# First feed-forward block: the four all-token sums computed on GpSimd instead of VectorE, with new semaphores and adjusted counts

A Trainium2 kernel in raw Bass, reviewed for correctness before it was run.

## The reference

~~~python
import math
import jax, jax.numpy as jnp
from jax import lax
import numpy as np
D_MODEL = 1024
BATCH = 1
SEQ = 512
DEPTH = 2
HEAD_DIM = 64
N_DIFF = 4
DIFF_V = 2 * HEAD_DIM
N_FOX = 8
N_SB = 8
N_BRANCH = 3
D_FF = 2816
Q_BLOCK = 128
EPS = 1e-6
SUBLN_EPS = 1e-5
A_QK = N_DIFF * 2 * HEAD_DIM
W_A = N_DIFF * DIFF_V
W_B = N_FOX * HEAD_DIM
W_C = N_SB * HEAD_DIM
IN_SIZES = (A_QK, A_QK, W_A, W_B, W_B, W_B, N_FOX, W_C, W_C, W_C, N_BRANCH * D_MODEL)
N_IN = 9 * 512 + N_FOX + N_BRANCH * D_MODEL
kernel_name = "hybrid_diff_fox_stickbreak_macaron"
def _rmsnorm(x, g, eps=EPS):
    x32 = x.astype(jnp.float32)
    y = x32 * lax.rsqrt(jnp.mean(x32 * x32, axis=-1, keepdims=True) + eps)
    return (y * g.astype(jnp.float32)).astype(x.dtype)
def _swiglu(x, w1, w3, w2):
    return (jax.nn.silu(x @ w1) * (x @ w3)) @ w2
def _alibi_slopes(n_heads):
    return jnp.asarray([2.0 ** (-8.0 * (h + 1) / n_heads) for h in range(n_heads)], jnp.float32)
def _sweep(block_fn, seq):
    out = lax.map(block_fn, jnp.arange(seq // Q_BLOCK))
    nb, b, h, qb, e = out.shape
    return out.transpose(1, 0, 3, 2, 4).reshape(b, nb * qb, h * e)
def _diff_attention(q, k, v, lq1, lk1, lq2, lk2, subln_g, lam_init):
    b, s = q.shape[:2]
    q = q.reshape(b, s, N_DIFF, 2, HEAD_DIM)
    k = k.reshape(b, s, N_DIFF, 2, HEAD_DIM)
    v = v.reshape(b, s, N_DIFF, DIFF_V)
    f32 = jnp.float32
    lam = (jnp.exp(jnp.sum(lq1.astype(f32) * lk1.astype(f32)))
           - jnp.exp(jnp.sum(lq2.astype(f32) * lk2.astype(f32))) + lam_init)
    slopes = _alibi_slopes(N_DIFF)[:, None, None, None]
    scale = 1.0 / math.sqrt(HEAD_DIM)
    key_pos = jnp.arange(s)
    def block(i):
        qb = lax.dynamic_slice_in_dim(q, i * Q_BLOCK, Q_BLOCK, axis=1)
        dist = (i * Q_BLOCK + jnp.arange(Q_BLOCK))[:, None] - key_pos[None, :]
        logits = (jnp.einsum('bqhcd,bkhcd->bhcqk', qb, k).astype(f32) * scale
                  - slopes * dist.astype(f32))
        logits = jnp.where(dist >= 0, logits, -jnp.inf)
        p = jax.nn.softmax(logits, axis=-1)
        attn = p[:, :, 0] - lam * p[:, :, 1]
        return jnp.einsum('bhqk,bkhe->bhqe', attn.astype(v.dtype), v)
    o = _sweep(block, s).reshape(b, s, N_DIFF, DIFF_V)
    o = _rmsnorm(o, subln_g, SUBLN_EPS) * (1.0 - lam_init)
    return o.reshape(b, s, W_A)
def _forgetting_attention(q, k, v, f_logit, f_bias):
    b, s = q.shape[:2]
    q = q.reshape(b, s, N_FOX, HEAD_DIM)
    k = k.reshape(b, s, N_FOX, HEAD_DIM)
    v = v.reshape(b, s, N_FOX, HEAD_DIM)
    f32 = jnp.float32
    log_f = jax.nn.log_sigmoid(f_logit.astype(f32) + f_bias.astype(f32))
    c = jnp.cumsum(log_f, axis=1).transpose(0, 2, 1)
    scale = 1.0 / math.sqrt(HEAD_DIM)
    key_pos = jnp.arange(s)
    def block(i):
        qb = lax.dynamic_slice_in_dim(q, i * Q_BLOCK, Q_BLOCK, axis=1)
        cq = lax.dynamic_slice_in_dim(c, i * Q_BLOCK, Q_BLOCK, axis=2)
        dist = (i * Q_BLOCK + jnp.arange(Q_BLOCK))[:, None] - key_pos[None, :]
        logits = (jnp.einsum('bqhd,bkhd->bhqk', qb, k).astype(f32) * scale
                  + cq[..., :, None] - c[..., None, :])
        logits = jnp.where(dist >= 0, logits, -jnp.inf)
        p = jax.nn.softmax(logits, axis=-1)
        return jnp.einsum('bhqk,bkhe->bhqe', p.astype(v.dtype), v)
    return _sweep(block, s)
def _stick_breaking_attention(q, k, v):
    b, s = q.shape[:2]
    q = q.reshape(b, s, N_SB, HEAD_DIM)
    k = k.reshape(b, s, N_SB, HEAD_DIM)
    v = v.reshape(b, s, N_SB, HEAD_DIM)
    f32 = jnp.float32
    scale = 1.0 / math.sqrt(HEAD_DIM)
    key_pos = jnp.arange(s)
    def block(i):
        qb = lax.dynamic_slice_in_dim(q, i * Q_BLOCK, Q_BLOCK, axis=1)
        dist = (i * Q_BLOCK + jnp.arange(Q_BLOCK))[:, None] - key_pos[None, :]
        strict = dist > 0
        z = jnp.einsum('bqhd,bkhd->bhqk', qb, k).astype(f32) * scale
        log_keep = jnp.where(strict, jax.nn.log_sigmoid(-z), 0.0)
        later = lax.cumsum(log_keep, axis=3, reverse=True) - log_keep
        w = jnp.where(strict, jnp.exp(jax.nn.log_sigmoid(z) + later), 0.0)
        return jnp.einsum('bhqk,bkhe->bhqe', w.astype(v.dtype), v)
    return _sweep(block, s)
def setup_inputs(seed: int = 0) -> dict:
    key = jax.random.key(seed)
    ks = jax.random.split(key, 24)
    f32 = jnp.float32
    def nrm(k, shape, fan_in):
        return jax.random.normal(k, shape, f32) * fan_in ** -0.5
    def gain(k, shape):
        return 1.0 + 0.05 * jax.random.normal(k, shape, f32)
    return {
        "x": jax.random.normal(ks[0], (BATCH, SEQ, D_MODEL), f32),
        "ffn1_norm": gain(ks[1], (DEPTH, D_MODEL)),
        "ffn1_w1": nrm(ks[2], (DEPTH, D_MODEL, D_FF), D_MODEL),
        "ffn1_w3": nrm(ks[3], (DEPTH, D_MODEL, D_FF), D_MODEL),
        "ffn1_w2": nrm(ks[4], (DEPTH, D_FF, D_MODEL), D_FF),
        "mix_norm": gain(ks[5], (DEPTH, D_MODEL)),
        "w_in": nrm(ks[6], (DEPTH, D_MODEL, N_IN), D_MODEL),
        "forget_bias": jax.random.uniform(ks[7], (DEPTH, N_FOX), f32, 1.0, 4.0),
        "diff_lq1": 0.1 * jax.random.normal(ks[8], (DEPTH, HEAD_DIM), f32),
        "diff_lk1": 0.1 * jax.random.normal(ks[9], (DEPTH, HEAD_DIM), f32),
        "diff_lq2": 0.1 * jax.random.normal(ks[10], (DEPTH, HEAD_DIM), f32),
        "diff_lk2": 0.1 * jax.random.normal(ks[11], (DEPTH, HEAD_DIM), f32),
        "diff_subln": gain(ks[12], (DEPTH, DIFF_V)),
        "proj_a": nrm(ks[13], (DEPTH, W_A, D_MODEL), W_A),
        "proj_b": nrm(ks[14], (DEPTH, W_B, D_MODEL), W_B),
        "proj_c": nrm(ks[15], (DEPTH, W_C, D_MODEL), W_C),
        "w_out": nrm(ks[16], (DEPTH, D_MODEL, D_MODEL), D_MODEL),
        "ffn2_norm": gain(ks[17], (DEPTH, D_MODEL)),
        "ffn2_w1": nrm(ks[18], (DEPTH, D_MODEL, D_FF), D_MODEL),
        "ffn2_w3": nrm(ks[19], (DEPTH, D_MODEL, D_FF), D_MODEL),
        "ffn2_w2": nrm(ks[20], (DEPTH, D_FF, D_MODEL), D_FF),
        "final_norm": gain(ks[21], (D_MODEL,)),
    }
def reference(x, ffn1_norm, ffn1_w1, ffn1_w3, ffn1_w2, mix_norm, w_in, forget_bias,
              diff_lq1, diff_lk1, diff_lq2, diff_lk2, diff_subln, proj_a, proj_b, proj_c,
              w_out, ffn2_norm, ffn2_w1, ffn2_w3, ffn2_w2, final_norm):
    split_idx = np.cumsum(IN_SIZES)[:-1].tolist()
    h = x
    b, s, _ = x.shape
    for l in range(DEPTH):
        h = h + 0.5 * _swiglu(_rmsnorm(h, ffn1_norm[l]), ffn1_w1[l], ffn1_w3[l], ffn1_w2[l])
        u = _rmsnorm(h, mix_norm[l])
        z = u @ w_in[l]
        (a_q, a_k, a_v, b_q, b_k, b_v, b_f, c_q, c_k, c_v, g) = jnp.split(z, split_idx, axis=-1)
        lam_init = 0.8 - 0.6 * math.exp(-0.3 * l)
        o_a = _diff_attention(a_q, a_k, a_v, diff_lq1[l], diff_lk1[l], diff_lq2[l],
                              diff_lk2[l], diff_subln[l], lam_init)
        o_b = _forgetting_attention(b_q, b_k, b_v, b_f, forget_bias[l])
        o_c = _stick_breaking_attention(c_q, c_k, c_v)
        gates = jax.nn.sigmoid(g.reshape(b, s, N_BRANCH, D_MODEL))
        m = (gates[:, :, 0] * (o_a @ proj_a[l])
             + gates[:, :, 1] * (o_b @ proj_b[l])
             + gates[:, :, 2] * (o_c @ proj_c[l]))
        h = h + m @ w_out[l]
        h = h + 0.5 * _swiglu(_rmsnorm(h, ffn2_norm[l]), ffn2_w1[l], ffn2_w3[l], ffn2_w2[l])
    return _rmsnorm(h, final_norm)
_drawn_inputs = setup_inputs
def setup_inputs(seed=0):
    import zlib
    import numpy as np
    out = dict(_drawn_inputs(seed))
    spreads = {}
    factors = {'diff_lq1': 3.531, 'diff_lk2': 3.203}
    for name, (base, spread) in spreads.items():
        noise = np.random.default_rng([zlib.crc32(name.encode()), seed]).standard_normal(out[name].shape)
        drawn = base * np.exp(spread * noise) if base else spread * noise
        out[name] = __import__('jax').numpy.asarray(drawn.astype(out[name].dtype))
    for name, factor in factors.items():
        out[name] = (out[name] * factor).astype(out[name].dtype)
    return out
~~~

## The kernel before

This version passed the check below.

Parts that the change does not touch are left out, as marked.

~~~python
from contextlib import ExitStack, contextmanager
import math
import numpy as np
import concourse.bass as bass
from concourse import mybir
F32 = mybir.dt.float32
F32R = mybir.dt.float32r
BF16 = mybir.dt.bfloat16
F16 = mybir.dt.float16
ACT = mybir.ActivationFunctionType
ALU = mybir.AluOpType
AX_X = mybir.AxisListType.X
P = 128
D_MODEL, SEQ, DEPTH, D_FF = 1024, 512, 2, 2816
HEAD = 64
N_DIFF, N_FOX, N_SB = 4, 8, 8
EPS, SUBLN_EPS = 1e-6, 1e-5
ND = D_MODEL // P
NF = D_FF // P
NQ = SEQ // P
NT = 4
SCALE = 1.0 / math.sqrt(HEAD)
LN_EXP = "natural_log_exp_and_others"
NEG = -1.0e30
FAR = 3.0e38
UNIT = 8
SLOTS = 3
QK_TILES = 18
RAWS = SLOTS + 1
UP_UNITS = 2 * NF
W2_UNITS = 3
DOWN_UNITS = W2_UNITS * ND
PAIR_UNITS = 2 * W2_UNITS
FFN_UNITS = UP_UNITS + DOWN_UNITS
HEAD_UNITS = 9
TAIL_UNITS = 9
MIXER_UNITS = HEAD_UNITS * NT + TAIL_UNITS * ND // 2 + ND
LAYER_UNITS = 2 * FFN_UNITS + MIXER_UNITS
N_UNITS = DEPTH * LAYER_UNITS
PLAIN = 3
HALF = SEQ // 2
PIECES = 7
assert UP_UNITS % RAWS == 0 and 2 * PLAIN % SLOTS == 0 and MIXER_UNITS % SLOTS == 2
Q_OFF = [P * (NQ * (NQ + 1) - (i + 1) * (i + 2)) // 2 for i in range(NQ)]
K_OFF = [P * (j * NQ - j * (j - 1) // 2) for j in range(NQ)]
TRI = P * NQ * (NQ + 1) // 2
PT_OFF, PT_SIZE = K_OFF, TRI
V_COLS = 3 * 2 * SEQ
GAINS = 3 * DEPTH + 1
P_GAIN = 0
P_SUBLN = P_GAIN + GAINS * ND
P_FB = P_SUBLN + DEPTH
P_WF = P_FB + DEPTH
P_LAM = P_WF + DEPTH * ND * N_FOX
P_END = P_LAM + 4 * DEPTH
C_IDENT, C_ONES, C_SEL = 0, P, 2 * P
C_MASK = C_SEL + N_FOX + N_DIFF
C_EPS = C_MASK + 4
C_END = C_EPS + 2
R_CAUSAL, R_BEFORE, R_ONES, ROUNDED = 0, 1, 2, 3
MASK_ZEROS = P + 2
TAIL_ORDER = (1, 2, 0)
LATE = tuple(range(PLAIN, NF, 2))
GROUPS = (LATE[:4], LATE[4:8])
PLAIN_DOWN = (0, 1, *range(2, NF - 2, 2), *LATE[8:-1], NF - 2, NF - 1)
N_PLAIN = len(PLAIN_DOWN)
FIRST_PLACE = 3 * UNIT // 4
LAST_SLOT = 3
LAST_PLACES = (6, 0, 1, 2, 3, 0, 1)
LAST_RIGHT = 2
LEFT_FIRST, LEFT_AHEAD = 4, 5
assert N_PLAIN + 2 * 4 == NF and 2 * N_PLAIN == 3 * UNIT + 4
LANDINGS = tuple(DEPTH * (2 * (UP_UNITS // RAWS + DOWN_UNITS // RAWS) + HEAD_UNITS * NT // SLOTS + TAIL_UNITS // SLOTS
                              + (TAIL_UNITS * (ND // 2 - 1) + RAWS - 1 - k) // RAWS + (ND + SLOTS - 1 - k) // SLOTS)
                 for k in range(SLOTS))
ALIBI_L, ALIBI_R = 4 * N_FOX, 5 * N_FOX
STORES = (0, 2, 4, 6, 8)
ROW_BANKS = (3, 0, 1, 5)
IDLE_PRODUCTS = 14
# ... lines 80 to 87 left out
class Counts:
    def __init__(self, eng, sems):
        self.eng = eng
        self.reg, self.more, self.base = {}, {}, {}
        for s in sems:
            self.reg[s] = eng.alloc_register(f"count_{len(self.reg)}_{eng.engine}".replace(".", "_"))
            eng.reg_mov(self.reg[s], 0)
            self.more[s], self.base[s] = 0, 0
    def value(self, sem, ahead=0):
        if self.base[sem] is None:
            self.base[sem] = self.eng.snap(self.reg[sem])
        return self.base[sem] + (self.more[sem] + ahead)
    def skip(self, sem, n=1):
        self.more[sem] += n
    def next(self, sem, n=1):
        self.more[sem] += n
        return self.value(sem)
    def peek(self, sem, n=1):
        return self.value(sem, n)
    def fold(self):
        for s, n in self.more.items():
            if n:
                self.eng.reg_add(self.reg[s], self.reg[s], n)
            self.more[s] = 0
            self.base[s] = None
    def read(self):
        for s in self.reg:
            self.base[s] = None
    @contextmanager
    def turns(self, first, last):
# ... lines 118 to 123 left out
def trunk(nc, x, stream, params, const, const_r, const_b, out):
    ctx = ExitStack()
    with ctx:
        def sb(name, cols, dt=F32):
            return ctx.enter_context(nc.sbuf_tensor(name, [P, cols], dt))
        def sb_two(name, cols):
            with nc.sbuf_tensor(name + "_whole", [P, cols], F32) as values:
                pass
            return values, sb(name, cols, F32R)
        O_HI, O_LO = 0, 3 * NT * SEQ
        QK = 2 * O_LO
        PT_HI = QK + QK_TILES * SEQ
        PT_LO = PT_HI + PT_SIZE
        AREA = PT_LO + PT_SIZE + 2 * P
        assert AREA >= NF * 2 * SEQ
        M_HI, M_LO, SPARE = QK, QK + ND * SEQ, QK + 2 * ND * SEQ
# ... lines 140 to 157 left out
        before_b, causal_w = masks[:, 0:NQ * P], masks[:, MASK_ZEROS:]
        par = sb("par", P_END)
        lam = sb("lam", 16)
        stat = sb("stat", 24)
# ... lines 162 to 189 left out
        FIRST, SECOND_LATE, BOTH_LATE = range(3)
# ... lines 191 to 194 left out
        ACROSS, TURNED, ALL = range(3)
        SUMS_AT = (NF - 1) * 2 * SEQ
        def token_sum(which, k, tail=False):
# ... lines 198 to 207 left out
            return parts
        def whole(which, k, tail=False):
            m = which * 4 + k
            at = 8 * 2 * SEQ + m * HALF
# ... lines 212 to 214 left out
        DIFF, SCALED, SECOND, OWN, LAST = range(5)
        DOWN = 2
# ... lines 217 to 222 left out
        def hidden_sum(which, k):
# ... lines 224 to 226 left out
            if which == DIFF:
                return v_area[:, at:at + HALF], v_area[:, 4 * HALF + at:4 * HALF + at + HALF]
            if which == OWN:
                return v_area[:, 8 * HALF + at:8 * HALF + at + HALF], u_lo[:, last_two:last_two + HALF]
            return u_hi[:, last_two:last_two + HALF], area[:, NF * 2 * SEQ + at:NF * 2 * SEQ + at + HALF]
        def hidden_sum_whole(which, k):
# ... lines 233 to 235 left out
            if which == DIFF:
                return v_area_whole[:, 4 * HALF + at:4 * HALF + at + HALF]
            if which == OWN:
                return u_lo_whole[:, last_two:last_two + HALF]
            return area_whole[:, NF * 2 * SEQ + at:NF * 2 * SEQ + at + HALF]
# ... lines 241 to 246 left out
        def banks(s):
            return 3 * s, 3 * s + 1, 3 * s + 2
        def h_half(d, right):
            return h[:, d * SEQ + right * HALF:d * SEQ + right * HALF + HALF]
        def piece(w, k):
# ... lines 252 to 261 left out
        def piece_source(n, units, tail=False):
            if n == 2:
                return third_place(tail)
            which, part = ((0, 0), (1, 0), None, (0, 1), (0, 0), (0, 1), (1, 1))[n]
            return raw_piece(units[which], part)
        TURNS = (3, 6, 0, 1, 2, 7, 4, 5)
# ... lines 268 to 287 left out
        acc_hi, acc_lo = (w[:, (PIECES - 1) * SEQ:PIECES * SEQ] for w in (w_hi, w_lo))
        forget_rest, key_sums = (v_area_whole[:, k * SEQ:(k + 1) * SEQ] for k in range(2))
        SQ = tile(5)
        def row_bank(a, b):
            return ROW_BANKS[a + 2 * b]
        def row_result(a, b):
            at = ND * HALF + (2 * a + b) * SEQ
            return scratch[:, at:at + SEQ]
        mean_log, row_rstd = stat[:, 0:2], stat[:, 2:4]
        def token_side(right):
            return slice(right * HALF, (right + 1) * HALF)
        o_sq_hi, o_sq_lo = val(0, 0), val(0, 1)
        ps = ctx.enter_context(nc.psum_tensor("ps", [P, 8, SEQ], F32))
        AUX, OB, SB0 = 2, 3, 4
        def slot(w, k, b=0):
            return w[:, (k * UNIT + b) * P:(k * UNIT + b + 1) * P]
        def sem(name):
            return ctx.enter_context(nc.semaphore(name))
        x_landed = [sem(f"x_landed{k}") for k in range(4)]
        warm_set = sem("warm_set")
        cst_landed = sem("cst_landed")
        par_landed = sem("par_landed")
        small_landed = sem("small_landed")
        const_set = sem("const_set")
        zeros_set = sem("zeros_set")
        landed = [sem(f"landed{k}") for k in range(RAWS)]
        sum_set = sem("sum_set")
        snap_set = sem("snap_set")
        w_hi_set = sem("w_hi_set")
        w_set = sem("w_set")
        unit_done = sem("unit_done")
        vec_done = sem("vec_done")
        act_done = sem("act_done")
        pads_set = sem("pads_set")
        h_set = sem("h_set")
        sq_set = sem("sq_set")
        acc_set = sem("acc_set")
        acc_hi_set = sem("acc_hi_set")
        acc_lo_set = sem("acc_lo_set")
        u_hi_set = sem("u_hi_set")
        u_set = sem("u_set")
        ms_set = sem("ms_set")
        rstd_set = sem("rstd_set")
        gate_in = sem("gate_in")
        gate_out = sem("gate_out")
        hid_set = sem("hid_set")
        g_hi_set = sem("g_hi_set")
        g_set = sem("g_set")
        g_part_set = sem("g_part_set")
        first_half_set = sem("first_half_set")
        lam_in = sem("lam_in")
        lam_mm = sem("lam_mm")
        lam_out = sem("lam_out")
        wf_hi_set = sem("wf_hi_set")
        wf_set = sem("wf_set")
# ... lines 343 to 471 left out
                base = layer * LAYER_UNITS
                up_loads(base, (0, 1, 2))
                down_loads(base + UP_UNITS)
                loads(base, FFN_UNITS, HEAD_UNITS * NT + TAIL_UNITS - SLOTS)
                tail_loads(base + (FFN_UNITS + HEAD_UNITS * NT + TAIL_UNITS))
                end = base + (FFN_UNITS + MIXER_UNITS)
                load_next(end + 2, 2)
                load_next(end, 0)
                load_next(end + 1, 1)
                up_loads(end, (2, 0, 1))
                down_loads(end + UP_UNITS, layer == DEPTH - 1)
            for first, end in zip(STORES, STORES[1:]):
                at = slice(first * HALF, end * HALF)
                sp.wait_ge(y_set, end)
                sp.dma_start(out[:, at], scratch[:, at]).then_inc(stored, 16)
            for a in range(2):
                for b in range(2):
                    sp.wait_ge(y_set if b else y_rows_set, ND + a + 1 if b else a + 1)
                    at = slice(ND * HALF + (2 * a + b) * SEQ, ND * HALF + (2 * a + b + 1) * SEQ)
                    sp.dma_start(out[:, at], row_result(a, b)).then_inc(stored, 16)
            sp.wait_ge(stored, 16 * (len(STORES) - 1 + 4))
            for k in range(SLOTS):
                sp.wait_ge(landed[k], 16 * LANDINGS[k])
        @block.gpsimd
        def _(pool):
            pool.memset(area[:, 0:SEQ].bitcast(F32), 0.0).then_inc(warm_set, 1)
            pool.memset(masks[:, P:MASK_ZEROS + (NQ - 1) * P], 0.0).then_inc(zeros_set, 1)
            for layer in range(DEPTH):
                pool.wait_ge(forget_mm, layer + 1)
                pool.memset(q_rest(2, 0)[half(1), :].bitcast(F32), 0.0).then_inc(pads_set, 1)
                pool.wait_ge(pads_set, 2 * layer + 1)
                pool.memset(q_rest(2, 1)[half(0), :].bitcast(F32), 0.0).then_inc(pads_set, 1)
        @block.tensor
        def _(pe):
            c = Counts(pe, [acc_lo_set, g_part_set, snap_set, w_set, u_set, acc_set, rstd_set, hid_set, g_set, h_set, wf_set, staged,
                            rows_set, qk_set, v_set, max_set, prob_set, pt_set, o_sq, o_rstd, o_norm,
                            o_whole_set, o_set, tail_read, m_set, pads_set])
            def three(dst, hi, lo, x_hi, x_lo, start, stop, **kw):
                pe.matmul(dst, hi, x_hi, start=start, stop=False, **kw)
                pe.matmul(dst, hi, x_lo, start=False, stop=False, **kw)
                return pe.matmul(dst, lo, x_hi, start=False, stop=stop, **kw)
            def u(k):
                return u_hi[:, k * SEQ:(k + 1) * SEQ], u_lo[:, k * SEQ:(k + 1) * SEQ]
            def u_unit(bank, k, part=(0, UNIT), first=False):
                if part[0] == 0:
                    pe.wait_ge(w_set, c.next(w_set))
                for b in range(*part):
                    if first:
                        pe.wait_ge(u_set, c.next(u_set))
                    last = three(ps[:, bank, :], slot(w_hi, k, b), slot(w_lo, k, b), *u(b),
                                 start=b == 0, stop=b == UNIT - 1)
                return last
            def whole_sum_of_squares():
                pe.wait_ge(acc_set, c.next(acc_set, ND))
                pe.matmul(ps[:, 7, :], ones, acc, start=True, stop=True).then_inc(ms_set, 1)
            def sum_of_squares():
# ... lines 528 to 530 left out
                pe.matmul(ps[:, 7, :], ones_r[:], acc_lo, start=False, stop=True).then_inc(ms_set, 1)
            def product(n, dst, x, start, at_place=None):
                pe.wait_ge(w_set, c.next(w_set))
                for k in range(4):
                    at = (n if at_place is None else at_place) * SEQ + k * P
                    last = three(dst, w_hi[:, at:at + P], w_lo[:, at:at + P], *x(k), start=start and k == 0,
                                 stop=k == 3, skip_group_check=True)
# ... lines 538 to 569 left out
            def down_pair(n):
# ... lines 571 to 589 left out
                pieces_set()
                product(2, sums, lambda k: hidden_sum(OWN, k), False, place(2))
                pieces_set()
                product(3, first[:, left], lambda k: hidden_half(1, k, 0), False, place(3))
# ... lines 594 to 597 left out
                pieces_set()
                product(6, second[:, left], lambda k: hidden_sum(LAST, k), False, place(6))
                pe.wait_ge(snap_set, c.next(snap_set))
                plain_down(LAST_SLOT, of, False)
# ... lines 602 to 607 left out
            def last_down_pair():
# ... lines 609 to 627 left out
                pe.wait_ge(snap_set, c.next(snap_set))
                product(2, sums, lambda k: hidden_sum(OWN, k), False, LAST_PLACES[2])
                product(3, first[:, left], lambda k: hidden_half(1, k, 0), False, LAST_PLACES[3])
                pe.wait_ge(snap_set, c.next(snap_set, 2))
                product(4, sums, lambda k: hidden_sum(SECOND, k), False, LAST_PLACES[4])
                c.skip(w_set)
                product(5, first[:, right], lambda k: hidden_half(1, k, 1), False, LAST_PLACES[5])
                product(6, second[:, left], lambda k: hidden_sum(LAST, k), False, LAST_PLACES[6])
                blocks = [(k, b) for k in (2, LAST_SLOT) for b in range(4 if k == LAST_SLOT else UNIT)]
                for k, b in blocks:
# ... lines 638 to 835 left out
            FIRST_BANKS = (0, 5, 6)
# ... lines 837 to 860 left out
            def branch_product(k0, b0, of, n, k):
# ... lines 862 to 869 left out
                if b == UNIT - 1 or k == NT - 1:
                    last.then_inc(unit_done if b == UNIT - 1 else proj_mm, 1)
            def branch_products(k0, b0, of, waits=None):
                for n in range(len(TAIL_ORDER)):
                    if waits:
# ... lines 875 to 929 left out
        def times(gain):
            return par[:, bass.ds(gain, 1)]
        wf_bank = area[:, PT_HI:PT_HI + ND * P]
        def neg_max(buf, i):
# ... lines 934 to 942 left out
        def wf_source(layer, k):
            at = P_WF + layer * (ND * N_FOX) + k * N_FOX
            return par[:, bass.ds(at, N_FOX)].unsqueeze(1).broadcast_to([P, HEAD // N_FOX, N_FOX])
        def wf_part(k, part):
            at = k * P + part * HEAD
# ... lines 948 to 960 left out
        def _(act):
            act.dma_start(par[:], params).then_inc(par_landed, 16)
            act.preload_act_table_set(LN_EXP)
            c = Counts(act, [acc_set, sum_set, *landed, unit_done, act_done, h_set, ms_set, gate_in, hid_set, forget_in,
                             staged, turned, score_set, max_set, probs_turned, o_mm, o_ms,
                             o_whole_set, o_norm, tail_read, m_mid])
            def hi(dst, src):
                return act.activation(dst, src, ACT.Copy)
            def split(k, after=1, raw=None, blocks=UNIT):
                raw = k if raw is None else raw
                if after:
                    act.wait_ge(unit_done, c.next(unit_done, after))
# ... lines 973 to 988 left out
                act.activation(u_lo_whole[:, bass.ds(at, n)], h[:, bass.ds(at, n)], ACT.Copy, scale=times(gain)
                               ).then_inc(gained_set, 1)
            def squares_hi():
                act.wait_ge(acc_set, c.next(acc_set, ND))
                hi(acc_hi, acc).then_inc(acc_hi_set, 1)
            def norm(first=False):
                if not first:
                    act.preload_act_table_set(LN_EXP)
                act.wait_ge(ms_set, c.next(ms_set))
                act.activation(rstd[:], ps[:, 7, :], ACT.Ln, bias=cst[:, C_EPS:C_EPS + 1],
                               scale=1.0 / D_MODEL).then_inc(act_done, 1)
                act.wait_ge(act_done, c.next(act_done))
                act.activation(rstd[:], rstd[:], ACT.Exp, scale=-0.5).then_inc(rstd_set, 1)
            def silu(t):
                act.wait_ge(gate_in, c.next(gate_in))
                act.activation(t, t, ACT.Silu).then_inc(gate_out, 1)
            def hidden_hi(at):
                act.wait_ge(hid_set, c.next(hid_set))
                hi(area[:, bass.ds(at, SEQ)], area_whole[:, bass.ds(at + SEQ, SEQ)]).then_inc(g_hi_set, 1)
            def scaled(k, gain, tail=False):
                act.activation(whole(SCALED, k, tail), h_half(k, 1), ACT.Copy, scale=times(gain)).then_inc(u_hi_set, 1)
            def across_hi(k, tail=False):
                act.wait_ge(sum_set, c.next(sum_set))
                hi(token_sum(ACROSS, k, tail)[0], whole(DIFF, k, tail)).then_inc(u_hi_set, 1)
            def turned_sum_hi(k, tail=False):
                act.wait_ge(sum_set, c.next(sum_set, 1 if k else 5))
                hi(token_sum(TURNED, k, tail)[0], whole(OWN, k, tail)).then_inc(u_hi_set, 1)
            def all_sum_hi(k, tail=False):
                act.wait_ge(sum_set, c.next(sum_set))
                hi(token_sum(ALL, k, tail)[0], whole(LAST, k, tail)).then_inc(u_hi_set, 1)
            def second_hi(k, tail=False):
                hi(token_half(k, 1)[0], whole(SECOND, k, tail)).then_inc(u_hi_set, 1)
            def product_done():
                act.wait_ge(unit_done, c.next(unit_done))
            def piece_hi(n, units, tail=False, at_place=None):
                if n == 0:
                    for k in units:
                        act.wait_ge(landed[k], c.next(landed[k], 16))
                elif n in (1, 2, 5):
                    act.wait_ge(sum_set, c.next(sum_set, 2 if n == 1 else 1))
                hi(piece(w_hi, n if at_place is None else at_place), piece_source(n, units, tail)).then_inc(w_hi_set, 1)
            def snap(s, n, of=None):
                to = (gate_half(s, 0), up_half(s, 0), gate_half(s, 1), up_half(s, 1))[n]
                act.activation(to, half_bank((of or banks(s))[2 if n == 1 else 0]), ACT.Copy).then_inc(snap_set, 1)
            def pair_hi(s, at, first=False, early=False):
                product_done()
                snap(s, 0)
                if first:
                    piece_hi(5, raws(1))
                    piece_hi(6, raws(1))
                piece_hi(0, raws(s))
                if not first:
                    silu(gate_tile(1 - s))
                product_done()
                snap(s, 1)
                product_done()
                snap(s, 2)
# ... lines 1046 to 1070 left out
            def last_pair_hi(s, at):
# ... lines 1072 to 1092 left out
                for k in range(4):
                    hidden_sum_hi(OWN, k)
            def down_hi(n, at, gain, final, to_mixer):
                s, last = n % 2, n == ND // 2 - 1
# ... lines 1097 to 1106 left out
                else:
                    for k in range(4):
                        hidden_sum_hi(LAST, k)
                product_done()
                down_piece(1)
# ... lines 1112 to 1144 left out
            def ffn(gain, final=False, first=False, to_mixer=False):
                own = gain - ND
                scaled(0, own)
                scaled(1, own + 1)
                scaled(2, own + 2)
                scaled(3, own + 3)
                if first:
                    c.skip(acc_set, ND)
                else:
                    squares_hi()
                if first:
                    split(0, raw=3)
                across_hi(0)
                across_hi(1)
                across_hi(2)
                across_hi(3)
                if not first:
                    split(0, raw=3)
                turned_sum_hi(0)
                turned_sum_hi(1)
                turned_sum_hi(2)
                turned_sum_hi(3)
                if first:
                    split(1, raw=0)
                norm(first)
                if first:
                    act.wait_ge(lam_mm, 1)
                    act.activation(lam[:, 4:8], ps[:, 6, 0:2 * DEPTH], ACT.Exp).then_inc(lam_out, 1)
                act.preload_act_table(ACT.Silu)
                all_sum_hi(0)
                silu(plain_tile(0))
                if not first:
                    split(1, raw=0)
                all_sum_hi(1)
                all_sum_hi(2)
                all_sum_hi(3)
                hidden_hi(0)
                split(2, raw=1)
                silu(plain_tile(1))
                product_done()
                piece_hi(0, raws(1))
                piece_hi(1, raws(1))
                hidden_hi(2 * SEQ)
                product_done()
                piece_hi(2, raws(1))
                piece_hi(3, raws(1))
                silu(plain_tile(2))
                product_done()
                piece_hi(4, raws(1))
                second_hi(0)
                second_hi(1)
                second_hi(2)
                second_hi(3)
                pair_hi(0, PLAIN * (2 * SEQ), first=True, early=first)
                with c.turns(0, (NF - PLAIN - 3) // 2) as i:
                    at = i * (4 * SEQ) + (PLAIN + 1) * (2 * SEQ)
                    pair_hi(1, at)
                    pair_hi(0, at + 2 * SEQ)
                pair_hi(1, (NF - 2) * (2 * SEQ))
                last_pair_hi(0, (NF - 1) * (2 * SEQ))
                c.fold()
                for n in range(ND // 2):
                    down_hi(n, 2 * n * SEQ, gain + 2 * n, final, to_mixer)
# ... lines 1208 to 1573 left out
        def _(dve):
# ... lines 1575 to 1579 left out
            def lo(dst, src, hi_part):
                return dve.tensor_tensor(dst, src, hi_part.bitcast(F32), ALU.subtract)
            def split(k, raw=None, blocks=UNIT):
                dve.wait_ge(w_hi_set, c.next(w_hi_set))
                at = slice(k * UNIT * P, (k * UNIT + blocks) * P)
# ... lines 1585 to 1633 left out
            def second(k, gain, tail=False):
                dve.scalar_tensor_tensor(whole(SECOND, k, tail), h_half(k + 4, 1), times(gain), whole(SCALED, k, tail),
                                         ALU.mult, ALU.add).then_inc(sum_set, 1)
                c.skip(sum_set)
            def turned_sum(k, gain, tail=False):
                dve.wait_ge(sum_set, c.peek(sum_set, -3))
                dve.scalar_tensor_tensor(whole(OWN, k, tail), h_half(k, 0), times(gain), whole(SECOND, k, tail),
                                         ALU.mult, ALU.subtract).then_inc(sum_set, 1)
                c.skip(sum_set)
            def all_sum(k, gain, tail=False):
                dve.wait_ge(sum_set, c.peek(sum_set, -3))
                dve.scalar_tensor_tensor(whole(LAST, k, tail), h_half(k + 4, 0), times(gain), whole(OWN, k, tail),
                                         ALU.mult, ALU.add).then_inc(sum_set, 1)
                c.skip(sum_set)
            def sum_lo(parts, which, k, tail=False):
                dve.wait_ge(u_hi_set, c.next(u_hi_set))
                lo(parts[1], whole(which, k, tail), parts[0]).then_inc(u_set, 1)
            def piece_lo(n, units, tail=False, at_place=None):
                dve.wait_ge(w_hi_set, c.next(w_hi_set))
                to = n if at_place is None else at_place
                lo(piece(w_lo, to), piece_source(n, units, tail), piece(w_hi, to)).then_inc(w_set, 1)
                c.skip(w_set)
            def first_sum(units):
                dve.wait_ge(w_set, c.value(w_set))
                r = raw_piece(units[0], 0)
                dve.tensor_tensor(r, raw_piece(units[1], 0), r, ALU.subtract).then_inc(sum_set, 1)
                c.skip(sum_set)
            def across_sum(units):
                dve.wait_ge(sum_set, c.value(sum_set))
                r = raw_piece(units[1], 0)
                dve.tensor_tensor(r, raw_piece(units[1], 1), r, ALU.subtract).then_inc(sum_set, 1)
# ... lines 1665 to 1669 left out
            def all_four(units, tail=False):
                dve.wait_ge(w_set, c.value(w_set))
                r = raw_piece(units[0], 1)
                dve.tensor_tensor(r, r, third_place(tail), ALU.add).then_inc(sum_set, 1)
# ... lines 1674 to 1687 left out
            def gate_norm(s):
                dve.wait_ge(vec_done, c.value(vec_done))
                dve.tensor_tensor(gate_tile(s), gate_tile(s), rstd[:], ALU.mult).then_inc(gate_in, 1)
            def hidden_first(s, at):
# ... lines 1692 to 1729 left out
            def hidden_own(k):
                dve.wait_ge(sum_set, c.peek(sum_set, -3))
                dve.tensor_tensor(hidden_sum_whole(OWN, k), hidden_whole(0, k, 0), hidden_sum_whole(SECOND, k),
                                  ALU.subtract).then_inc(sum_set, 1)
                c.skip(sum_set)
            def hidden_all(k):
                dve.wait_ge(sum_set, c.peek(sum_set, -3))
                dve.tensor_tensor(hidden_sum_whole(LAST, k), hidden_whole(1, k, 0), hidden_sum_whole(OWN, k), ALU.add
                                  ).then_inc(sum_set, 1)
                c.skip(sum_set)
# ... lines 1740 to 1768 left out
            def hidden_parts(which):
                dve.wait_ge(sum_set, c.value(sum_set))
                for k in range(4):
                    if which == FIRST:
# ... lines 1773 to 1791 left out
            def down_vec(n, at, gain, final, to_mixer):
# ... lines 1793 to 1811 left out
                if n == 0:
                    dve.wait_ge(g_hi_set, c.next(g_hi_set, 4))
                    for k in range(4):
                        hidden_sum_lo(OWN, k)
                down_piece(3)
                all_four(units, DOWN)
# ... lines 1818 to 1824 left out
                if n == 0:
# ... lines 1826 to 1828 left out
                    for k in range(4):
                        hidden_sum_lo(LAST, k)
                if not (final and last):
                    split(LAST_SLOT, 2 * s + 1, 4)
# ... lines 1833 to 1860 left out
            def lambdas():
                dve.wait_ge(lam_out, 1)
                for layer in range(DEPTH):
                    e = 4 + 2 * layer
                    value, weight = lam[:, layer:layer + 1], lam[:, 2 + layer:3 + layer]
                    dve.tensor_tensor(value, lam[:, e + 1:e + 2], lam[:, e:e + 1], ALU.subtract).then_inc(vec_done, 1)
                    dve.wait_ge(vec_done, c.next(vec_done))
                    dve.tensor_scalar(value, value, -lam_init(layer), None, ALU.add).then_inc(vec_done, 1)
                    dve.wait_ge(vec_done, c.next(vec_done))
                    dve.tensor_scalar(weight, par[:, P_SUBLN + layer:P_SUBLN + layer + 1], 1.0 - lam_init(layer), None,
                                      ALU.mult).then_inc(vec_done, 1)
                    dve.wait_ge(vec_done, c.next(vec_done))
            def last_products(n, at):
                dve.wait_ge(unit_done, c.next(unit_done))
                halved(at, down_banks(n % 2)[1])
            def ffn(gain, final=False, first=False, to_mixer=False):
                own = gain - ND
                across(0, own)
                across(1, own + 1)
                across(2, own + 2)
                across(3, own + 3)
                if first:
                    split(0, raw=3)
                second(0, own + 4)
                second(1, own + 5)
                second(2, own + 6)
                second(3, own + 7)
                if not first:
                    squares_lo()
                turned_sum(0, own)
                turned_sum(1, own + 1)
                turned_sum(2, own + 2)
                turned_sum(3, own + 3)
                if not first:
                    split(0, raw=3)
                sum_lo(token_sum(ACROSS, 0), DIFF, 0)
                sum_lo(token_sum(ACROSS, 1), DIFF, 1)
                sum_lo(token_sum(ACROSS, 2), DIFF, 2)
                sum_lo(token_sum(ACROSS, 3), DIFF, 3)
                all_sum(0, own + 4)
                all_sum(1, own + 5)
                all_sum(2, own + 6)
                all_sum(3, own + 7)
                if first:
                    split(1, raw=0)
                sum_lo(token_sum(TURNED, 0), OWN, 0)
                sum_lo(token_sum(TURNED, 1), OWN, 1)
                sum_lo(token_sum(TURNED, 2), OWN, 2)
                sum_lo(token_sum(TURNED, 3), OWN, 3)
                dve.wait_ge(rstd_set, c.next(rstd_set))
                plain_gate(0)
                sum_lo(token_sum(ALL, 0), LAST, 0)
                plain_up(0)
                if not first:
                    split(1, raw=0)
                sum_lo(token_sum(ALL, 1), LAST, 1)
                sum_lo(token_sum(ALL, 2), LAST, 2)
                sum_lo(token_sum(ALL, 3), LAST, 3)
                hidden_lo(0)
                plain_gate(1)
                split(2, raw=1)
                plain_up(1)
                piece_lo(0, raws(1))
                first_sum(raws(1))
                across_sum(raws(1))
                third_sum(raws(1))
                hidden_lo(2 * SEQ)
                piece_lo(1, raws(1))
                plain_gate(2)
                piece_lo(2, raws(1))
                piece_lo(3, raws(1))
                all_four(raws(1))
                plain_up(2)
# ... lines 1934 to 1952 left out
            def forget(layer):
# ... lines 1954 to 1966 left out
                dve.wait_ge(vec_done, c.next(vec_done))
                dve.tensor_scalar(y, y, par[:, bass.ds(layer + P_FB, 1)], None, ALU.add).then_inc(forget_in, 1)
                dve.wait_ge(forget_in, layer * 4 + 1)
                dve.tensor_scalar(neg, y, -1.0, 0.0, ALU.mult, ALU.max).then_inc(vec_done, 1)
# ... lines 1971 to 2013 left out
            def rows(head, branch, hd):
                o = half(1 - hd)
                dve.tensor_scalar(q_rest(branch, hd)[o, :], bias_l[o, :], cst[o, bass.ds(head + C_SEL, 1)], None,
                                  ALU.mult).then_inc(rows_set, 1)
            def block_max(buf, i):
# ... lines 2019 to 2022 left out
            def share_out(buf, i, done):
# ... lines 2024 to 2026 left out
                q = query_block(buf, i)
                dve.tensor_scalar(q, q, inverse(buf, i), None, ALU.mult).then_inc(done, 1)
                c.skip(done)
            def share_out_all(buf):
# ... lines 2031 to 2033 left out
                for i in range(NQ):
                    q = query_block(buf, i)
                    dve.tensor_scalar(q, q, inverse(buf, i), None, ALU.mult).then_inc(vec_done, 1)
                c.skip(vec_done, NQ)
            def differences(layer):
# ... lines 2039 to 2041 left out
                dve.wait_ge(vec_done, c.next(vec_done))
                dve.tensor_scalar(inverses(1), inverses(1), lam[:, bass.ds(layer, 1)], None, ALU.mult).then_inc(vec_done, 1)
                dve.wait_ge(vec_done, c.next(vec_done))
                for i in range(NQ):
# ... lines 2046 to 2206 left out
            def gate(k, d=1):
                dve.wait_ge(unit_done, c.next(unit_done))
                dve.tensor_tensor(first_gate(k, d), ps[:, k, :], rstd[:], ALU.mult).then_inc(tail_read, 1)
                c.skip(tail_read)
            def plain_mix(n, bank, d, before, done=None):
                m, part = tile(7 if d else 4), tile(5)
                if done:
# ... lines 2214 to 2238 left out
            def gates_vec(p, n, mixed):
# ... lines 2240 to 2245 left out
                else:
# ... lines 2247 to 2252 left out
                    gate_sums(p, 2)
            def pieces_vec(units, p=0, mixed=None):
                piece_lo(0, units, True)
                first_sum(units)
# ... lines 2257 to 2281 left out
            def products_vec(p, mixed):
# ... lines 2283 to 2317 left out
                mixed_lo(d + 1, 6, mixed)
            def pair_mix(bank, gates, done, n=0, mixes=None):
                m, part = tile(6), tile(7)
                dve.wait_ge(done, c.next(done))
# ... lines 2322 to 2410 left out
            dve.tensor_tensor(stat[:, 0:2 * DEPTH], par[:, P_LAM:P_LAM + 2 * DEPTH],
                              par[:, P_LAM + 2 * DEPTH:P_LAM + 4 * DEPTH], ALU.mult).then_inc(lam_in, 1)
            dve.wait_ge(x_landed[0], 16)
            u_part(0, P_GAIN)
# ... lines 2415 to 2528 left out
def small_params(a):
    p = np.zeros((P, P_END), np.float32)
    gains = []
    for n in range(DEPTH):
        gains += [a["ffn1_norm"][n], a["mix_norm"][n], a["ffn2_norm"][n]]
        p[:, P_SUBLN + n] = a["diff_subln"][n]
        p[:, P_FB + n] = np.tile(a["forget_bias"][n], P // N_FOX)
# ... lines 2536 to 2542 left out
def kernel(**inputs):
# ... lines 2544 to 2554 left out
    aps = [nc.dram_tensor(name, v.shape, F32, kind="ExternalInput").ap() for name, v in arrays.items()]
    out = nc.dram_tensor("out", (P, ND * SEQ), F32, kind="ExternalOutput").ap()
# ... lines 2557 to 2563 left out
~~~

## The change

At the start of the kernel VectorE is the busy engine and GpSimd is idle. For the first feed-forward block only, the change computes the four `whole(LAST, k)` sums on GpSimd, as a multiply by the norm gain followed by an add of `whole(OWN, k)`. ScalarE waits for each sum on `first_all_set`. VectorE advances `sum_set` by four without doing the work, so every later count of that semaphore stays as it was.

~~~diff
--- before.py
+++ after.py
@@ -311,8 +311,10 @@
         const_set = sem("const_set")
         zeros_set = sem("zeros_set")
         landed = [sem(f"landed{k}") for k in range(RAWS)]
         sum_set = sem("sum_set")
+        first_all_in = sem("first_all_in")
+        first_all_set = sem("first_all_set")
         snap_set = sem("snap_set")
         w_hi_set = sem("w_hi_set")
         w_set = sem("w_set")
         unit_done = sem("unit_done")
@@ -495,8 +497,14 @@
         @block.gpsimd
         def _(pool):
             pool.memset(area[:, 0:SEQ].bitcast(F32), 0.0).then_inc(warm_set, 1)
             pool.memset(masks[:, P:MASK_ZEROS + (NQ - 1) * P], 0.0).then_inc(zeros_set, 1)
+            for k in range(4):
+                pool.wait_ge(sum_set, 8 + k + 1)
+                pool.tensor_scalar(whole(LAST, k), h_half(k + 4, 0), par[:, P_GAIN + 4 + k:P_GAIN + 5 + k], None, ALU.mult
+                                   ).then_inc(first_all_in, 1)
+                pool.wait_ge(first_all_in, k + 1)
+                pool.tensor_tensor(whole(LAST, k), whole(LAST, k), whole(OWN, k), ALU.add).then_inc(first_all_set, 1)
             for layer in range(DEPTH):
                 pool.wait_ge(forget_mm, layer + 1)
                 pool.memset(q_rest(2, 0)[half(1), :].bitcast(F32), 0.0).then_inc(pads_set, 1)
                 pool.wait_ge(pads_set, 2 * layer + 1)
@@ -1012,10 +1020,12 @@
                 hi(token_sum(ACROSS, k, tail)[0], whole(DIFF, k, tail)).then_inc(u_hi_set, 1)
             def turned_sum_hi(k, tail=False):
                 act.wait_ge(sum_set, c.next(sum_set, 1 if k else 5))
                 hi(token_sum(TURNED, k, tail)[0], whole(OWN, k, tail)).then_inc(u_hi_set, 1)
-            def all_sum_hi(k, tail=False):
+            def all_sum_hi(k, tail=False, first=False):
                 act.wait_ge(sum_set, c.next(sum_set))
+                if first:
+                    act.wait_ge(first_all_set, k + 1)
                 hi(token_sum(ALL, k, tail)[0], whole(LAST, k, tail)).then_inc(u_hi_set, 1)
             def second_hi(k, tail=False):
                 hi(token_half(k, 1)[0], whole(SECOND, k, tail)).then_inc(u_hi_set, 1)
             def product_done():
@@ -1170,15 +1180,15 @@
                 if first:
                     act.wait_ge(lam_mm, 1)
                     act.activation(lam[:, 4:8], ps[:, 6, 0:2 * DEPTH], ACT.Exp).then_inc(lam_out, 1)
                 act.preload_act_table(ACT.Silu)
-                all_sum_hi(0)
+                all_sum_hi(0, first=first)
                 silu(plain_tile(0))
                 if not first:
                     split(1, raw=0)
-                all_sum_hi(1)
-                all_sum_hi(2)
-                all_sum_hi(3)
+                all_sum_hi(1, first=first)
+                all_sum_hi(2, first=first)
+                all_sum_hi(3, first=first)
                 hidden_hi(0)
                 split(2, raw=1)
                 silu(plain_tile(1))
                 product_done()
@@ -1896,14 +1906,18 @@
                 sum_lo(token_sum(ACROSS, 0), DIFF, 0)
                 sum_lo(token_sum(ACROSS, 1), DIFF, 1)
                 sum_lo(token_sum(ACROSS, 2), DIFF, 2)
                 sum_lo(token_sum(ACROSS, 3), DIFF, 3)
-                all_sum(0, own + 4)
-                all_sum(1, own + 5)
-                all_sum(2, own + 6)
-                all_sum(3, own + 7)
                 if first:
+                    dve.wait_ge(sum_set, c.value(sum_set))
+                    dve.sem_inc(sum_set, 4)
+                    c.skip(sum_set, 4)
                     split(1, raw=0)
+                else:
+                    all_sum(0, own + 4)
+                    all_sum(1, own + 5)
+                    all_sum(2, own + 6)
+                    all_sum(3, own + 7)
                 sum_lo(token_sum(TURNED, 0), OWN, 0)
                 sum_lo(token_sum(TURNED, 1), OWN, 1)
                 sum_lo(token_sum(TURNED, 2), OWN, 2)
                 sum_lo(token_sum(TURNED, 3), OWN, 3)
~~~

## The check

The check is the build for the chip, then a run in the instruction-level simulator with its race detector on. The run must end, and the outputs must be finite and agree with the reference within bounds. The ways it can end:

A. it passes
B. a data race: two accesses to the same memory (SBUF, PSUM or DRAM) that nothing orders, a PSUM bank conflict among them
C. a semaphore race: a wait that different increments can meet, or an increment or clear that is not ordered with a wait and can change what the wait sees
D. deadlock or hang: instructions wait on each other for ever, whether the build finds the cycle, the simulator stops, or the run times out
E. NaN or inf turns up in an output or on the way
F. wrong values: finite, but they differ from the reference by more than the check allows
G. a read of memory that was never written or still holds another tile's data, or an access out of bounds
H. the build refuses the kernel: no space, an operand or instruction that the hardware rules do not allow, or a check of the builder such as low-precision accumulation
I. the chip stops the program with an error

## The review, before the run

**Count of `sum_set` (least trusted place).** In the first block VectorE increments it in order: `across` 1 to 4, `second` 5 to 8, `turned_sum` 9 to 12. ScalarE agrees: `across_hi` takes 1 to 4, and `turned_sum_hi(0)` jumps by 5 to 9.
- GpSimd waits `8 + k + 1`, that is 9 to 12, so step k follows `turned_sum(k)`. The removed `all_sum(k)` waited for the same value, `c.peek(sum_set, -3)`.
- VectorE then runs `wait_ge(sum_set, 12)`, `sem_inc(sum_set, 4)` and `skip(..., 4)`. The wait matters because a sequencer increment could otherwise overtake engine increments still in flight.
- With the wait, 13 to 16 can come only from `sem_inc`, and the next increment, in `first_sum`, makes 17 in program order. `all_sum_hi` consumes 13 to 16, so both engines' counters leave the block as before.
- What remains is whether the builder accepts `sem_inc` with a step of 4. No shown line uses it elsewhere.

**GpSimd inputs.** GpSimd waits on neither `x_landed` nor `par_landed`.
- Before `turned_sum(0)`, VectorE has run all four `second` calls. These read `h_half(k + 4, 1)` and gains, so VectorE is already ordered after those loads, and the `sum_set` wait carries that order to GpSimd.
- This assumes that one x load brings both token halves of a block. The four `x_landed` semaphores and `u_part(0, ...)` following `x_landed[0]` fit that.
- The gain column is `P_GAIN + 4 + k`. The old one was `own + 4 + k` with `own = gain - ND`, which is `P_GAIN` in the first block.

**The two GpSimd steps.** The add reads what the multiply wrote. The Trainium skill, GPSIMD Engine Reference, says consecutive Pool instructions are not a barrier between cores. `pool.wait_ge(first_all_in, k + 1)` supplies the order. In-place operation uses identical patterns, and the multiply covers the whole `[P, HALF]` range first, so nothing unwritten is read.

**Readers of `whole(LAST, k)`.** ScalarE waits `first_all_set >= k + 1`, then increments `u_hi_set`. VectorE's `sum_lo(token_sum(ALL, k), LAST, k)` waits on that count, so it follows GpSimd transitively. Four increments meet waits 1 to 4, once per run.

**New overlap.** Previously every `all_sum` preceded the TURNED low parts, and each `all_sum(k)` preceded `all_sum_hi(k)`. Now the TURNED low parts may run beside GpSimd.
- The `whole` tiles have offsets 8192 to 13312, hidden places 8 to 12. OWN is place 11 and LAST is place 12.
- Token sums must outlive the up products, during which hidden tiles overwrite those places, so they cannot share them.
- `sum_lo(token_sum(TURNED, k), OWN, k)` only reads OWN, which is compatible with GpSimd's read.
- `split(1, raw=0)` touches the weight buffers. Plain hidden tiles use places 0 to 2.

**Reuse.** Hidden tiles in places 11 and 12, and later writes to `h`, come after VectorE's `u_hi_set` waits for all four sums. These follow all four `first_all_set` increments.

**Deadlock.** GpSimd performs its warm and zero memsets before the new waits. It then needs only VectorE's turned sums, which need nothing from GpSimd's new work. ScalarE needs GpSimd, and VectorE needs ScalarE only afterwards. `pads_set` work belongs to the later mixer. No cycle.

**Legality and numerics.** All operands are SBUF and start at partition 0; the outputs use the same F32 view that VectorE wrote, and no PSUM is touched. Splitting the multiply-add into two fp32 instructions changes at most rounding. Later blocks take the `else` branch with their former `all_sum` calls; `first_all_set` is waited on only when `first` is true. The change adds two more semaphores to the list shown; the core has 256, of which some are reserved.

Chances: A 83%, B 5%, C 3%, D 2%, E 0.5%, F 1%, G 0.5%, H 4.5%, I 0.5%.

Forecast: A.

## The result

The version passed the check. It also gave the right result on a Trainium2 chip.

## An earlier try

An earlier version of this change read memory that it had not written, or went out of bounds:

~~~text
RuntimeError: Attempt to read data for sbuf tensor area_whole (id: 15) accessed memory that's uninitialized
~~~

From that version to this one:

~~~diff
--- before.py
+++ after.py
@@ -1902,18 +1902,19 @@
                 turned_sum(2, own + 2)
                 turned_sum(3, own + 3)
                 if not first:
                     split(0, raw=3)
                 sum_lo(token_sum(ACROSS, 0), DIFF, 0)
                 sum_lo(token_sum(ACROSS, 1), DIFF, 1)
                 sum_lo(token_sum(ACROSS, 2), DIFF, 2)
                 sum_lo(token_sum(ACROSS, 3), DIFF, 3)
                 if first:
+                    dve.wait_ge(sum_set, c.value(sum_set))
                     dve.sem_inc(sum_set, 4)
                     c.skip(sum_set, 4)
                     split(1, raw=0)
                 else:
                     all_sum(0, own + 4)
                     all_sum(1, own + 5)
                     all_sum(2, own + 6)
                     all_sum(3, own + 7)
                 sum_lo(token_sum(TURNED, 0), OWN, 0)
~~~

## Which parts matter

Each of these was run through the same check:

- the change without its part at lines 499 to 499 (from `for layer in range(DEPTH):`) of the kernel before: deadlocked ("DeadlockException: Deadlock detected! / simulate(): machine quiescent with 47 timeline(s) still parked — deadlock: /   core 0 I-1044: parked on SemWait { wait: SyncWait { sync_type: semaphore, id: 145, ant_name: Some("forget_mm"), wait_mode: sem_ge_imm, wait_value: Some(1), wait_reg: None }, receive_overhead_ns: 35 }")
- the change without its part at lines 1900 to 1906 (from `all_sum(0, own + 4)`) of the kernel before: failed with a data race ("RaceCondition: Single-core race (core 0) / WRITE(area_whole) without proper synchronization with prior op WRITE(area_whole) which is DVE instruction #39, but this WRITE is only synchronized with DVE instructions through #31. / Prior Instruction I-23836 : DVE TensorScalarPtr wait:S[sum_set]>=9 out=[dt.float32@area_whole_set+12288:[[24320, 128], [1, 256]]] in=[dt.float32@h_set+2048:[[4096, 128], [1, 256]], dt.float32@par_set+4:[[196, 128], [1, 1]], dt.float32@area_whole_set+11264:[[24320, 128], [1, 256]]] op0=AluOpType.mult reverse0=False op1=AluOpType.add")

## Why

**Count of `sum_set`.** In the first block VectorE's increments are `across` 1 to 4, `second` 5 to 8 and `turned_sum` 9 to 12. The `sem_inc` supplies 13 to 16 in place of the four removed `all_sum` calls. ScalarE jumps by five to 9 in `turned_sum_hi(0)` and takes 13 to 16 in `all_sum_hi`. `c.skip(sum_set, 4)` keeps VectorE's own count level, so later waits need no change.

**The wait before `sem_inc`.** `dve.wait_ge(sum_set, c.value(sum_set))` waits for 12, the last `turned_sum`. The earlier try differs only by lacking this line, and it failed with "accessed memory that's uninitialized" in `area_whole`.

`sem_inc` works on no data, so without the wait it can be carried out while the turned sums are still in flight. The Trainium skill, "PSUM — Partial Sum Buffer", says that a sequencer instruction waits only for the dispatch of earlier engine instructions, not for their completion. If only eight increments had arrived, four more would make 12. That would meet all GpSimd waits, `8 + k + 1`, and ScalarE's waits for 9 to 12, before any `turned_sum` had completed. The message names neither the reader nor the bytes; GpSimd's add and `turned_sum_hi` both read `whole(OWN, k)` and both fit.

**One writer of `whole(LAST, k)`.** With the VectorE part left out, VectorE kept its `all_sum` calls beside the GpSimd loop, and the run reported two unordered writes. The prior write waits for `sum_set` 9, which is `c.peek(sum_set, -3)` at a count of 12, so it is `all_sum(0)`. Its output offset is 8 × 1024 + 16 × 256 = 12288, which is `whole(LAST, 0)`. Its inputs `h+2048`, `par+4` and offset 11264 are `h_half(4, 0)`, gain column 4 and `whole(OWN, 0)`, the operands that GpSimd now takes for k = 0.

The numbers fit too. If #31 is `turned_sum(0)`, then three turned sums (#32 to #34) and four `sum_lo` (#35 to #38) put `all_sum(0)` at #39. So the wait for 9 orders GpSimd after `turned_sum(0)` and no further. That is enough for reading `whole(OWN, 0)`, and in the final code VectorE makes no `all_sum` call in this block; the hidden tiles that later reuse those bytes come after the `u_hi_set` waits.

**The hand-over to ScalarE.** In code order ScalarE reaches `all_sum_hi(0)`, with `act.wait_ge(first_all_set, k + 1)`, after `turned_sum_hi` and `norm`. The holder is GpSimd's new loop, which stands before its `forget_mm` wait. With that loop left out, nothing raises `first_all_set`, and the run deadlocked.

The printed instruction, parked on `forget_mm` at 1, is consistent with GpSimd's next wait, far down the chain. ScalarE stops at the missing sum, and VectorE, after `plain_gate(0)`, at the `u_hi_set` wait of `sum_lo(token_sum(ALL, 0), LAST, 0)`. The mixer's `forget_mm` is then never reached. The message shows one of 47 parked timelines, so the middle of this chain is read from the code.

**The two GpSimd steps.** `pool.wait_ge(first_all_in, k + 1)` lets the add start only when the multiply has completed. In this block VectorE's `sum_lo` reads LAST after ScalarE's `u_hi_set` increment, which follows `first_all_set`.

**Not settled.** Leaving out the `first_all_in` wait or ScalarE's `first_all_set` wait was not run. A GpSimd wait one too low was not run. No timing is shown, so whether the block became faster is open.

## On a chip

The version gave the right result on a Trainium2 chip, so correctness there was observed, though how many runs is not shown. A simulator pass alone leaves the time open: the Trainium skill, "SBUF — State Buffer", says that a VectorE instruction with two SBUF inputs contends with a GpSimd instruction that reads SBUF. The low-part subtractions on VectorE that may now run beside GpSimd's loop are of that kind, and no timing is shown.

## The review in hindsight

The forecast was right. The deciding step was at `wait_ge(sum_set, 12)`: "The wait matters because a sequencer increment could otherwise overtake engine increments still in flight." The earlier try, which lacks exactly that line, bears it out.

The review also paired each GpSimd wait of 9 to 12 with its `turned_sum` and followed LAST from GpSimd through ScalarE to VectorE. The two runs with a part left out agree with both: the race report puts the wait for 9 eight VectorE instructions before `all_sum(0)`, and without GpSimd's loop the kernel deadlocks.

Its remaining doubt, "whether the builder accepts `sem_inc` with a step of 4", was fair to leave open, since no other shown line uses it. The build accepted it.

## What to carry to other kernels

When work moves to another engine and a bare semaphore increment stands in for the removed instruction's increment, check that the bare increment waits until all earlier increments of that semaphore have arrived; without this wait the earlier try read unwritten memory. Recount every waiter of that semaphore, on every engine, with numbers. Check also that the old writer is gone and that the new writer's signal is really raised: in the runs above a writer left in place gave a race, and a missing one gave a deadlock reported at a different semaphore.
